# A change to a kernel

A Trainium2 kernel in raw Bass. Each change is traced through the code before it is run; then its result is given, and at the end why.

## The inputs

From the reference program:

~~~python
D_MODEL = 1024
BATCH = 1
SEQ = 1024
DEPTH = 1
DEC_BATCH = 8
DEC_SEQ = 1
PAST_LEN = 2048
PAGE_SIZE = 128
MLA_HEADS = 8
MLA_Q_RANK = 256
MLA_KV_RANK = 128
MLA_NOPE_DIM = 64
MLA_ROPE_DIM = 32
MLA_V_DIM = 64
MLA_LATENT = MLA_KV_RANK + MLA_ROPE_DIM
DIL_PATTERNS = ((128, 1), (512, 4), (2048, 16))
DIL_GROUP_HEADS = 4
DIL_HEADS = DIL_GROUP_HEADS * len(DIL_PATTERNS)
DIL_HEAD_DIM = 64
D_FF = 2816
ROPE_THETA = 10000.0
RMS_EPS = 1e-6
Q_BLOCK = 128
N_BRANCHES = 2
IN_SPLITS = (MLA_Q_RANK, MLA_KV_RANK, MLA_ROPE_DIM,
             DIL_HEADS * DIL_HEAD_DIM, DIL_HEADS * DIL_HEAD_DIM, DIL_HEADS * DIL_HEAD_DIM,
             N_BRANCHES * D_MODEL)
IN_COLS = sum(IN_SPLITS)
kernel_name = "mla_dilated_gated_macaron_step"
~~~

The reference program's inputs, by name, type and shape:

~~~text
x_prompt: float32 [1, 1024, 1024]
x_sample: float32 [8, 1, 1024]
cache_mla: float32 [1, 160, 128, 160]
cache_win0: float32 [1, 8, 128, 2, 4, 64]
cache_win1: float32 [1, 8, 512, 2, 4, 64]
cache_win2: float32 [1, 8, 2048, 2, 4, 64]
page_table: int32 [8, 16]
norm_ffn1: float32 [1, 1024]
ffn1_w_gate: float32 [1, 1024, 2816]
ffn1_w_up: float32 [1, 1024, 2816]
ffn1_w_down: float32 [1, 2816, 1024]
norm_mix: float32 [1, 1024]
w_in: float32 [1, 1024, 4768]
b_gate: float32 [1, 2048]
mla_q_norm: float32 [1, 256]
mla_kv_norm: float32 [1, 128]
mla_w_uq: float32 [1, 256, 768]
mla_w_uk: float32 [1, 128, 8, 64]
mla_w_uv: float32 [1, 128, 8, 64]
w_o_mla: float32 [1, 512, 1024]
w_o_dil: float32 [1, 256, 1024]
w_out: float32 [1, 1024, 1024]
norm_ffn2: float32 [1, 1024]
ffn2_w_gate: float32 [1, 1024, 2816]
ffn2_w_up: float32 [1, 1024, 2816]
ffn2_w_down: float32 [1, 2816, 1024]
norm_final: float32 [1024]
~~~

## The kernel

This version passes the check below. Parts that the changes do not touch are left out, as marked.

~~~python
from contextlib import ExitStack
import numpy as np
import concourse.bass as bass
from concourse import mybir
F32 = mybir.dt.float32
F32R = mybir.dt.float32r
BF16 = mybir.dt.bfloat16
U16 = mybir.dt.uint16
I32 = mybir.dt.int32
ALU = mybir.AluOpType
ACT = mybir.ActivationFunctionType
AX = mybir.AxisListType.X
P = 128
D = 1024
KD = D // P
SEQ = 1024
NS = 8
TOK = SEQ + NS
PAST = 2048
TILES = [(0, 352), (352, 352), (704, 328)]
NT = len(TILES)
TW = 352
DFF = 2816
NF = DFF // P
NPAIR = NF // 2
EPS = 1e-6
GROUPS = [(128, 1), (512, 4), (2048, 16)]
NG = 3
GH = 4
HD = 64
STRIDE = [1, 4, 8]
# ... lines 32 to 35 left out
MSCALE = float(96 ** -0.5)
DSCALE = float(HD ** -0.5)
U_FFN = 3 * NF
# ... lines 39 to 45 stand in the diff
N_UNIT = U_FFN2 + U_FFN
RING = 4
RAW = 2
UW = 1024
# ... lines 50 to 59 left out
NREC = 8
# ... lines 61 to 67 left out
def build(nc, io):
    with ExitStack() as ctx:
# ... lines 70 to 76 left out
        ones = sb("ones", [P, P])
# ... lines 78 to 80 left out
        eps = sb("eps", [P, 1])
        zero = sb("zero", [P, 1])
# ... lines 83 to 97 left out
        def at(offset, name, shape, dt=F32):
            n = 4
            for s in shape[1:]:
                n *= s
            assert offset % 32 == 0 and offset + n <= ARENA, (name, offset, n)
            return nc.alloc_sbuf_tensor_at(name, shape, dt, offset=base + offset)
        x = at(123872, "x", [P, KD, TOK])
        raw = at(156896, "raw", [P, RAW, UW])
        w_hi = at(165088, "w_hi", [P, RING, UW], F32R)
        w_lo = at(181472, "w_lo", [P, RING, UW], F32R)
        u_hi = at(0, "u_hi", [P, KD, TOK], F32R)
        u_lo = at(33024, "u_lo", [P, KD, TOK], F32R)
# ... lines 110 to 115 left out
        rstd = at(111488, "rstd", [P, TOK])
        xn = at(99072, "xn", [P, 3, TW])
        cq = at(66048, "cq", [P, 2, TOK])
# ... lines 119 to 125 stand in the diff
        rq = at(111488, "rq", [P, TOK])
        rope_c = at(115616, "rope_c", [P, TOK])
        rope_s = at(119744, "rope_s", [P, TOK])
# ... lines 129 to 176 left out
        v_g = [at(24576 * s + 16384, f"v_g{s}", [P, 8, 256]) for s in range(2)]
# ... lines 178 to 192 left out
        ps = ctx.enter_context(nc.psum_tensor("ps", [P, 8, 512], F32))
# ... lines 194 to 201 left out
        split_done = sem("split_done")
        unit_used = sem("unit_used")
# ... lines 204 to 218 left out
        down_evac = sem("down_evac")
        proj_ready = sem("proj_ready")
        act_read = sem("act_read")
        dve_read = sem("dve_read")
# ... lines 223 to 226 left out
        v_ready = sem("v_ready")
        v_evac = sem("v_evac")
        v_stored = [sem(f"v_stored{s}") for s in range(2)]
        bias_ready = sem("bias_ready")
        small_sq = sem("small_sq")
        small_ss = sem("small_ss")
        small_std = sem("small_std")
# ... lines 234 to 266 left out
        x_kept = sem("x_kept")
# ... lines 268 to 315 left out
        def tile(t):
            return slice(TILES[t][0], TILES[t][0] + TILES[t][1])
# ... lines 318 to 336 left out
        def lower(eng, V, q, t, m):
            e = KD * t + m
            eng.wait_ge(u_hi_done, 24 * q + e + 1)
            V.tensor_tensor(u_lo[:, m, tile(t)], xn[:, e % 3, 0:TILES[t][1]], u_hi[:, m, tile(t)].bitcast(F32),
                            ALU.subtract).then_inc(u_ready, 1)
        def group_tile(g, n):
            s, per = STRIDE[g], SEQ // P // STRIDE[g]
            first = n // per + (n % per) * P * s
            return slice(first, first + (P - 1) * s + 1, s)
        def prev_tile(g, n):
            return (g == 0 and n > 0) or (g == 1 and n % 2 == 1)
        def n_act_read(c, t):
            if c < 2:
                return 2 * t + c + 1
# ... lines 351 to 357 stand in the diff
        PT_GROUPS = []
        for s, (h, i) in enumerate(STEPS):
            for a in range(0, i + 1, 4):
                PT_GROUPS.append((s, a, min(4, i + 1 - a)))
# ... lines 362 to 367 stand in the diff
        DD_PARTS = {DD_LAST: range(0, 3), DD_LAST + 2: range(3, 6), DD_LAST + 4: range(6, NS)}
        DD_S = [ps[0:32, 6, 256:384], ps[0:32, 6, 384:512], ps[0:32, 7, 256:384]]
        win_in = [io["cache_win0"], io["cache_win1"], io["cache_win2"]]
        win_out = [io["win0_out"], io["win1_out"], io["win2_out"]]
        block = ctx.enter_context(nc.Block())
        @block.sync
        def _(sp):
            def load_unit(n, s):
                sp.dma_start(raw[:, s], io["wstream"][bass.ds(n, 1)].rearrange("a p c -> p (a c)")
                             ).then_inc(w_landed[s], 16)
            def shift_window(g, first, n):
                src = win_in[g][:, bass.ds(first + 1, n)].rearrange("b w k h e -> b w (k h e)")
                dst = win_out[g][:, bass.ds(first, n)].rearrange("b w k h e -> b w (k h e)")
                sp.dma_start(dst, src).then_inc(win_copied, 16)
            def load_x(t, chunks=slice(0, KD), landed=None):
                sp.dma_start(x[:, chunks, tile(t)], io["xT"].rearrange("m p t -> p m t")[:, chunks, tile(t)]
                             ).then_inc(landed or x_landed[t], 16)
            load_x(0, slice(0, KD // 2), x_first_landed)
            load_x(0, slice(KD // 2, KD))
            sp.dma_start(ones[:], io["ones"]).then_inc(norm_const_landed, 16)
            sp.dma_start(gains[:], io["gains"]).then_inc(norm_const_landed, 16)
            for n in range(RAW):
                load_unit(n, n)
            for t in range(1, NT):
                load_x(t)
            for dst, src in ((ident, "ident"), (identb.bitcast(U16), "identb"), (masks.bitcast(U16), "masks"),
                             (rope_m, "rope_m"), (rope_c, "rope_c"), (rope_s, "rope_s"), (seq_mask, "seq_mask"),
                             (pages, "pages")):
                sp.dma_start(dst[:], io[src]).then_inc(const_landed, 16)
            ROWS2, ROWS1 = 89, 73
            N2, N1 = (GROUPS[2][0] - 1) // ROWS2, (GROUPS[1][0] - 1) // ROWS1
            with sp.Fori(0, N2) as i:
                for k in range(4):
                    sp.wait_ge(split_done, 4 * i + k + 1)
                    load_unit(4 * i + (k + RAW), k % RAW)
                shift_window(2, i * ROWS2, ROWS2)
            for n in range(4 * N2 + RAW, U_MIX):
                sp.wait_ge(split_done, n - RAW + 1)
                load_unit(n, n % RAW)
                if n == 4 * N2 + RAW + 1:
                    sp.wait_ge(down_evac, 2 + 24 * NPAIR)
                    sp.dma_start(io["x_mid"], x[:].rearrange("p m t -> p (m t)")).then_inc(x_kept, 16)
            sp.wait_ge(proj_ready, 96)
            sp.dma_start(pw_raw[:], io["pairw"][0]).then_inc(pw_landed, 16)
            sp.wait_ge(const_landed, 16 * N_CONST)
            sp.wait_ge(x_kept, 16)
            sp.wait_ge(rope_add, 4 * 12)
            sp.wait_ge(split_done, U_MIX)
            for p in range(4):
                with sp.Fori(0, 2 * NPG) as j:
                    page = sp.value_load(pages[0:1, bass.ds(j + 2 * NPG * p, 1)], min_val=0,
                                         max_val=io["cache_mla"].shape[1] - 1)
                    sp.dma_start(latn[:, bass.ds(j + 2 * NPG * p, 1), :],
                                 io["cache_mla"][0, bass.ds(page, 1)].rearrange("a p c -> p a c")
                                 ).then_inc(latn_landed[p], 16)
                if p < 3:
                    sp.wait_ge(pw_split, p + 1)
                    sp.dma_start(pw_raw[:], io["pairw"][p + 1]).then_inc(pw_landed, 16)
            sp.wait_ge(om_done, 9)
            sp.dma_start(wukT[:], io["wukT"]).then_inc(dec_landed, 16)
            sp.dma_start(wuv[:], io["wuv"]).then_inc(dec_landed, 16)
# ... lines 429 to 435 stand in the diff
            for s in range(2):
                sp.wait_ge(v_stored[s], 16 * N_VST[s])
# ... lines 438 to 440 left out
            for b in range(NS):
                sp.dma_start(q_b[:, b], io["q_nat"][b:b + 1].to_broadcast([P, NG * 256])).then_inc(kvd_landed[b], 16)
# ... lines 443 to 445 left out
                if b == 1:
                    sp.wait_ge(om_done, 11)
                    for k, name in enumerate(("q_rows", "k_rows", "v_rows")):
                        sp.dma_start(u_d[:, k], io[name]).then_inc(qd_landed, 16)
                    load_group(1)
            def load_records(g):
                for k in range(NREC):
                    sp.wait_ge(rec_stored[k], 16 * (3 if g == 2 else 2))
                sp.dma_start(recs[:, g], io["rec"][g].rearrange("(n p) c -> p n c", p=P)).then_inc(recs_landed, 16)
            for s, (g, n) in enumerate(GSTEPS):
# ... lines 456 to 462 left out
                sp.dma_start(io["rec"][g][group_tile(g, n)], rec[:, s % NREC]).then_inc(rec_stored[s % NREC], 16)
# ... lines 464 to 466 left out
                if s == DD_LAST + 8:
                    for m in range(EARLY):
                        sp.dma_start(gate_a[m][:], io["gates"][m]).then_inc(ga_landed, 16)
                if s == 22:
                    for unit in (U_MIX + 2, U_MIX + 3):
                        sp.wait_ge(split_done, unit - RAW + 1)
                        load_unit(unit, unit % RAW)
            load_records(2)
            for unit in (U_MIX + 4, U_MIX + 5):
                sp.wait_ge(split_done, unit - RAW + 1)
                load_unit(unit, unit % RAW)
            sp.wait_ge(g_mulA, NT * EARLY)
            for m in range(KD):
# ... lines 480 to 486 left out
                if 2 <= m < KD - 2:
                    n = U_MIX + 4 + m
                    sp.wait_ge(split_done, n - RAW + 1)
# ... lines 490 to 492 left out
                sp.dma_start(x[:, m], io["x_mid"][:, m * TOK:(m + 1) * TOK]).then_inc(x_back, 16)
            first = U_MIX + RAW + KD
            with sp.Fori(0, N1) as i:
                for k in range(4):
                    sp.wait_ge(split_done, 4 * i + (first + k - RAW + 1))
# ... lines 498 to 502 left out
            with sp.Fori(0, n_loop) as i:
                for k in range(4):
                    sp.wait_ge(split_done, 4 * i + (first + k - RAW + 1))
                    load_unit(4 * i + (first + k), (first + k) % RAW)
            for n in range(first + 4 * n_loop, N_UNIT):
                sp.wait_ge(split_done, n - RAW + 1)
                load_unit(n, n % RAW)
            for t in range(NT):
                sp.wait_ge(xn_done, 3 * 24 + KD * (t + 1))
                sp.dma_start(io["yT"].rearrange("m p t -> p m t")[:, :, tile(t)], x[:, :, tile(t)]
                             ).then_inc(y_stored, 16)
            sp.wait_ge(y_stored, 16 * NT)
            sp.wait_ge(win_copied, 16 * (N2 + N1 + 1))
# ... lines 516 to 530 stand in the diff
            def norm_adds(q):
                for t in range(1, NT):
                    for m in range(KD):
# ... lines 534 to 538 left out
            def split_units(first, end):
                with pool.Fori(first // RING, end // RING) as i:
                    for k in range(RING):
                        split_unit(RING * i + k, k, 32 * i + 16 * (k // RAW + 1), RING * i + k - RING + 1)
            def split_straight(first, end):
                for n in range(first, end):
                    split_unit(n, n % RING, 16 * (n // RAW + 1), n - RING + 1 if n >= RING else None)
            split_straight(0, 2)
            norm_adds(0)
            split_straight(2, RING)
            norm_lowers(0)
            split_units(RING, U_PROJ + 2)
            norm_adds(1)
# ... lines 552 to 558 stand in the diff
                pool.wait_ge(vp_ready, 2 * i + 1)
                nc.gpsimd.tensor_tensor(pw_hi[:], pw_raw[:], zero[:].to_broadcast([P, PW]),
                                        ALU.add).then_inc(pw_hi_done, 1)
                pool.wait_ge(pw_hi_done, i + 1)
                nc.gpsimd.tensor_tensor(pw_lo[:], pw_raw[:], pw_hi[:].bitcast(F32),
                                        ALU.subtract).then_inc(pw_split, 1)
# ... lines 565 to 586 left out
        def _(pe):
            mm = nc.tensor.matmul
# ... lines 589 to 592 left out
            def norm(q, t):
# ... lines 594 to 596 left out
                mm(ps[:, t, 0:TILES[t][1]], ones[:], acc[:, tile(t)], start=True, stop=True).then_inc(ss_ready, 1)
            def gate_up(f, c, n, s, released, q=None):
                pe.wait_ge(split_done, n + 2)
                for t in range(NT):
                    if q is not None and t == 1:
                        norm(q, 2)
                    for j, (bank, ready) in enumerate(((t, gate_ready), (3 + t, up_ready))):
                        if not (isinstance(f, int) and f == 0):
                            pe.wait_ge(silu_done if j == 0 else h_mul, 3 * f + (t - 2))
                        for k in range(KD):
# ... lines 607 to 611 left out
                            if released and t == 0 and j == 0 and k == 0:
                                a.then_inc(unit_used, released)
                        b.then_inc(ready, 1)
            def down_block(p, par, s, j, m, t):
                pe.wait_ge(down_evac, 24 * p + (j + 1))
                for c in range(2):
# ... lines 618 to 620 left out
                    if j == 0 and c == 0:
                        a.then_inc(unit_used, 2)
                b.then_inc(down_ready, 1)
            def down(p, par, n, s):
                pe.wait_ge(split_done, n + 2)
# ... lines 626 to 629 left out
            def last_down(p, n, q):
                pe.wait_ge(split_done, n + 2)
# ... lines 632 to 653 left out
            def chunk(n, s, bank0, free, released, tiles=range(NT), at_tile=0, first=False):
                pe.wait_ge(split_done, n + 1)
                for t in tiles:
                    if free is not None:
                        free(t)
                    for k in range(KD):
# ... lines 660 to 664 left out
                        if t == at_tile and k == 0:
                            a.then_inc(unit_used, released)
                    b.then_inc(proj_ready, 1)
            for t in range(NT):
                if t == 1:
                    norm(1, 2)
                for c in range(2):
                    chunk(U_PROJ + c, (U_PROJ + c) % RING, 3 * c, None, 2 - c, (t,), 2 * c, c == 0)
            for c in range(2, N_CHUNK):
                def free(t, c=c):
                    if c - 2 < 3:
                        pe.wait_ge(act_read, n_act_read(c - 2, t))
                    elif c - 2 == 3:
                        pe.wait_ge(kr_step, 3 * t + 2)
# ... lines 679 to 716 stand in the diff
                    last.then_inc(unit_used, 1)
                if c % 4 == 3:
                    last.then_inc(snat_ready, 1)
            pe.wait_ge(snat_evac, 3)
            pe.wait_ge(small_std, 6)
            A0 = n_act_read(15, 2)
            with pe.Fori(0, 4) as i:
# ... lines 724 to 729 left out
            with pe.Fori(0, 4) as i:
                pe.wait_ge(pw_split, i + 1)
                for h in range(2):
                    for t in range(NT):
# ... lines 734 to 738 left out
                        for k in range(2):
                            cols = slice((2 * h + k) * P, (2 * h + k + 1) * P)
                            _, last = mm3(ps[:, b, 0:TILES[t][1]], pw_hi[:, cols], pw_lo[:, cols],
# ... lines 742 to 745 left out
                for c in range(2):
                    half = slice(512 * c, 512 * c + 512)
                    _, last = mm3(ps[:, 6 + c, :], pw_hi[:, 512:640], pw_lo[:, 512:640],
# ... lines 749 to 751 left out
                for n in range(8):
                    out = ps[:, 6 + n // 4, (n % 4) * P:(n % 4 + 1) * P]
                    cols = slice(n * P, n * P + P)
# ... lines 755 to 763 left out
                def scores(s):
# ... lines 765 to 767 left out
                    for a in range(0, n + 1, 4):
                        w = min(4, n + 1 - a) * P
                        bank = 2 * (s % 2) + a // 4
# ... lines 771 to 776 left out
                def transposes(s):
                    pe.wait_ge(probs_done, 16 * i + s + 2)
                    for gr in GROUP_OF[s]:
                        _, a, w = PT_GROUPS[gr]
# ... lines 781 to 904 left out
            def gscores(s):
# ... lines 906 to 912 left out
                k0 = (n - 1 if two else n) * P
# ... lines 914 to 989 left out
            for m in range(KD):
# ... lines 991 to 993 left out
                for t in range(NT):
                    j = NT * m + t
                    bank = 2 * ((j + 2) % 3)
# ... lines 997 to 1032 left out
        def _(act):
# ... lines 1034 to 1116 left out
            norm(1, lambda t, m: act.wait_ge(down_evac, 2 + 24 * NPAIR - 24 + KD * t + m + 1))
            def store_roped(c):
                g, w = divmod(c - 4, 4)
                act.wait_ge(rope_add, 4 * (c - 4) + 4)
                dst = io["q_T"] if w < 2 else io["k_T"]
                act.dma_start(dst[g, w % 2], stage[:, (c - 4) % 3, 0:SEQ]).then_inc(stored[(c - 4) % 3], 16)
            for t in range(NT):
                for c in range(2):
                    act.wait_ge(proj_ready, 2 * t + c + 1)
                    A(cq[:, c, tile(t)], ps[:, 3 * c + t, 0:TILES[t][1]], ACT.Copy).then_inc(act_read, 1)
            for c in range(2, N_CHUNK):
                if c == 3:
                    continue
                for t in range(NT):
                    w = TILES[t][1]
                    act.wait_ge(proj_ready, 3 * c + t + 1)
                    bank = 3 * (c % 2) + t
                    if c == 2:
                        A(ckv[:, tile(t)], ps[:, bank, 0:w], ACT.Copy).then_inc(act_read, 1)
                    else:
# ... lines 1137 to 1141 left out
                        for q in range(4):
                            a, b = 32 * q, 32 * (q ^ 1)
                            last = A(swapped[a:a + 32, e % 2, 0:w], ps[b:b + 32, bank, 0:w], ACT.Copy)
                        last.then_inc(act_read, 1)
# ... lines 1146 to 1178 stand in the diff
            act.wait_ge(snat_evac, 3)
            nat = samp_nat[:].rearrange("b (g w) p -> b g (w p)", g=NG)
            act.dma_start(io["q_nat"].rearrange("b (g c) -> b g c", g=NG), nat[:, :, 0:256]).then_inc(snat_stored, 16)
            for g in range(NG):
                act.dma_start(win_out[g][:, GROUPS[g][0] - 1, 0].rearrange("b h e -> b (h e)"), nat[:, g, 256:512]
                              ).then_inc(snat_stored, 16)
                for name, c in (("q_rows", 0), ("k_rows", 256)):
                    act.dma_start(io[name].rearrange("(b h) (g e) -> b g h e", h=GH, g=NG)[:, g],
                                  nat[:, g, c:c + 256].rearrange("b (h e) -> b h e", h=GH)).then_inc(snat_stored, 16)
            P0 = 3 * N_CHUNK
            A0 = n_act_read(15, 2)
            with act.Fori(0, 4) as i:
                for k in range(4):
# ... lines 1192 to 1196 left out
                    for t in range(NT):
                        w = TILES[t][1]
                        act.wait_ge(proj_ready, 12 * i + (P0 + 3 * k + t + 1))
                        A(stage[:, slot, tile(t)], ps[:, 3 * (k % 2) + t, 0:w], ACT.Sigmoid,
                          bias=bias_col[:, k % 2:k % 2 + 1]).then_inc(act_read, 1)
                    act.wait_ge(act_read, 12 * i + (A0 + 3 * k + 3))
                    act.dma_start(io["gates"][bass.ds(4 * i + k, 1)].rearrange("a p t -> p (a t)"),
                                  stage[:, slot]).then_inc(stored[slot], 16)
# ... lines 1205 to 1208 left out
            for h in range(2):
                for r in (64, 96):
                    A(kT[h][r:r + 32, 0:SEQ], kr[64:96, 0:SEQ], ACT.Copy).then_inc(kT_rope, 1)
            A(ckv_s[:], ckv[:, SEQ:TOK], ACT.Copy).then_inc(kT_rope, 1)
            A(kr_s[:], kr[64:96, SEQ:TOK], ACT.Copy).then_inc(kT_rope, 1)
# ... lines 1214 to 1219 left out
            for s in range(2):
                act.wait_ge(v_stored[s], 16 * N_VST[s])
            with act.Fori(0, 4) as i:
                for h in range(2):
                    for t in range(NT):
                        act.wait_ge(q_ready, 6 * i + (3 * h + t + 1))
                        A(qT[h][0:64, tile(t)], ps[0:64, 3 * h + t, 0:TILES[t][1]], ACT.Copy).then_inc(q_copied, 1)
# ... lines 1227 to 1231 left out
                def copy_odd(s):
                    for gr in GROUP_OF[s]:
                        if gr % 2:
                            _, a, w = PT_GROUPS[gr]
# ... lines 1236 to 1262 left out
            da.by(A(dprobs[:], ps[0:64, 0:4, :].rearrange("p a c -> p (a c)"), ACT.Exp,
                    bias=s_stat[:, 3:4], scale=MSCALE, accum_out=s_stat[:, 4:5]))
# ... lines 1265 to 1287 left out
            for s in range(24):
# ... lines 1289 to 1292 left out
                for j in range(GH):
                    last = A(gprobs[:, s % 2, 256 * j:256 * j + w],
                             ps[:, 2 * (s % 2) + j // 2, 256 * (j % 2):256 * (j % 2) + w], ACT.Exp,
                             bias=rec[:, s % NREC, 256 + j:257 + j], scale=DSCALE,
# ... lines 1297 to 1316 left out
        def _(dve):
# ... lines 1318 to 1321 left out
            def normalize(q, t, m):
# ... lines 1323 to 1329 left out
                dst = xn[:, e % 3, 0:TILES[t][1]] if q < 3 else x[:, m, tile(t)]
# ... lines 1331 to 1359 left out
            def hidden(f, c, par):
                for t in range(NT):
# ... lines 1362 to 1369 left out
                    V.tensor_tensor(h_lo[:, par, c, tile(t)], h32[:, b, 0:w], h_hi[:, par, c, tile(t)].bitcast(F32),
                                    ALU.subtract).then_inc(h_ready, 1)
            def add_down_block(p, j, m, t):
                dve.wait_ge(down_ready, 24 * p + (j + 2))
                V.scalar_tensor_tensor(x[:, m, tile(t)], ps[:, 6 + j % 2, 0:TILES[t][1]], 0.5, x[:, m, tile(t)],
                                       ALU.mult, ALU.add).then_inc(down_evac, 1)
# ... lines 1376 to 1388 left out
            dve.sem_inc(down_evac, 2)
# ... lines 1390 to 1392 left out
            for c in range(3, N_CHUNK):
                for t in range(NT):
                    w = TILES[t][1]
                    bank = 3 * (c % 2) + t
# ... lines 1397 to 1413 left out
                    V.tensor_tensor(rot[:, e % 2, 0:w], ps[:, bank, 0:w], rope_c[:, tile(t)], ALU.mult
                                    ).then_inc(dve_read, 1)
                    V.tensor_tensor(swapped[:, e % 2, 0:w], swapped[:, e % 2, 0:w], rope_s[:, tile(t)], ALU.mult
                                    ).then_inc(rope_mul, 1)
                    dve.wait_ge(dve_read, n_dve_read(c, t))
# ... lines 1419 to 1421 left out
                    s = STRIDE[g]
                    wp = min(w, SEQ - TILES[t][0])
                    i0 = TILES[t][0] // s
                    out = stage[:, slot, 0:SEQ].rearrange("p (r i) -> p r i", r=s)[:, :, i0:i0 + wp // s]
                    V.tensor_tensor(out, rot[:, e % 2, 0:wp].rearrange("p (i r) -> p r i", r=s),
                                    swapped[:, e % 2, 0:wp].rearrange("p (i r) -> p r i", r=s), ALU.add
                                    ).then_inc(rope_add, 1)
# ... lines 1429 to 1441 stand in the diff
                for t in range(NT):
                    dve.wait_ge(small_std, 3 * k + t + 1)
                    n = st.by(V.reciprocal(r[:, tile(t)], r[:, tile(t)]))
                    dve.wait_ge(small_step, n)
                    for c in range(2 if k == 0 else 1):
# ... lines 1447 to 1455 stand in the diff
            for k in range(3):
                dve.wait_ge(c_hi_done, k + 1)
                src, hi, lo = ((cq[:, k], cq_hi[:, k], cq_lo[:, k]) if k < 2 else (ckv[:], ckv_hi[:], ckv_lo[:]))
                V.tensor_tensor(lo, src, hi.bitcast(F32), ALU.subtract).then_inc(c_ready, 1)
            for s in (pT_even, o_kept, om_done):
                dve.sem_inc(s, 1)
            with dve.Fori(0, 4) as i:
                for h in range(2):
# ... lines 1464 to 1469 left out
                    V.tensor_copy(qs_all[:, bass.ds(2 * i + h, 1), :],
                                  qT[h][:, SEQ:TOK].rearrange("p (a b) -> p a b", a=1)).then_inc(qs_kept, 1)
# ... lines 1472 to 1493 left out
                def copy_even(s):
                    for gr in GROUP_OF[s]:
                        if gr % 2 == 0:
                            _, a, w = PT_GROUPS[gr]
# ... lines 1498 to 1507 left out
                for c in range(2):
# ... lines 1509 to 1513 left out
                    V.tensor_tensor(om_lo[:, bass.ds(i, 1), half], ps[:, 4 + c:5 + c, :],
                                    om_hi[:, bass.ds(i, 1), half].bitcast(F32), ALU.subtract).then_inc(om_done, 1)
# ... lines 1516 to 1662 left out
            for g in range(NG):
                last = V.tensor_tensor(wgt[:, g], dsum[:, 1], nm[g], ALU.subtract)
# ... lines 1665 to 1680 left out
            for half in range(2):
                part = slice(4 * half, 4 * half + 4)
# ... lines 1683 to 1693 left out
            for k in range(4):
                half, c = divmod(k, 2)
                dve.wait_ge(od_hi_done, k + 1)
                cols = slice(half * 512, half * 512 + 512)
# ... lines 1698 to 1707 left out
            for j in range(NT * KD):
                m, t = divmod(j, NT)
                w = TILES[t][1]
                bank = 2 * ((j + 2) % 3)
# ... lines 1712 to 1742 left out
def order(g):
    return np.arange(SEQ).reshape(-1, STRIDE[g]).T.reshape(-1)
def weight_stream(w):
    def down_cols(a, cols):
        k = a.shape[0] // P
        return a[:, cols].reshape(k, P, -1).transpose(1, 0, 2).reshape(P, -1)
    units = []
# ... lines 1750 to 1764 left out
    w_in = w["w_in"][0]
    c_kv, c_kr, c_q = 256, 384, 416
    c_k, c_v, c_g = c_q + 768, c_q + 1536, c_q + 2304
    for c in range(3):
        units.append(down_cols(w_in, slice(c * P, c * P + P)))
    kr = np.concatenate([w_in[:, c_kr:c_q], w_in[:, c_kr + 16:c_q], w_in[:, c_kr:c_kr + 16],
                         np.zeros((D, 64), w_in.dtype)], axis=1)
    units.append(down_cols(kr, slice(0, P)))
    for g in range(NG):
# ... lines 1774 to 1782 stand in the diff
    for m in range(KD):
        cols = slice(m * P, m * P + P)
        units.append(np.concatenate([down_cols(w["w_o_mla"][0], cols), down_cols(w_dil, cols),
                                     np.zeros((P, 256), w_dil.dtype)], axis=1))
    for m in range(KD):
        units.append(down_cols(w["w_out"][0], slice(m * P, m * P + P)))
# ... lines 1789 to 1801 left out
def tables():
# ... lines 1803 to 1817 left out
    f = np.float32
    return {"rope_c": rope_c.astype(f), "rope_s": rope_s.astype(f), "rope_m": rope_m.astype(f),
            "masks": bf16_bits(masks), "seq_mask": seq_mask.astype(f),
            "ident": np.eye(P, dtype=f), "ones": np.ones((P, P), f),
            "identb": bf16_bits(np.eye(P))}
SCRATCH = {
    "q_T": (NG, 2, P, SEQ), "gates": (16, P, TOK), "x_mid": (P, KD * TOK), "rec": (NG, SEQ, 264), "q_nat": (NS, NG * 256),
# ... lines 1825 to 1831 stand in the diff
    import concourse.bacc as bacc
    from concourse.bass_utils import run_bass_kernel_spmd
    w = {k: np.asarray(v) for k, v in inputs.items()}
    xs = np.concatenate([w["x_prompt"].reshape(SEQ, D), w["x_sample"].reshape(NS, D)])
    def cols(v):
# ... lines 1837 to 1852 left out
    io = {}
    for name, a in arrays.items():
        io[name] = nc.dram_tensor(f"in_{name}", a.shape, mybir.dt.from_np(a.dtype), kind="ExternalInput").ap()
    for name, shape in SCRATCH.items():
        io[name] = nc.dram_tensor(f"scratch_{name}", shape, F32, kind="Internal").ap()
    for name, shape in OUTPUTS.items():
        io[name] = nc.dram_tensor(f"out_{name}", shape, F32, kind="ExternalOutput").ap()
    build(nc, io)
    r = run_bass_kernel_spmd(nc, [{f"in_{k}": v for k, v in arrays.items()}], core_ids=[0])
    out = {name: np.asarray(r.results[0][f"out_{name}"]) for name in OUTPUTS}
    y = out["yT"].reshape(D, TOK).T
    rows = np.concatenate([out["ckv_T"], out["kr_T"]]).T
# ... lines 1865 to 1873 stand in the diff
    return (y[:SEQ].reshape(1, SEQ, D), y[SEQ:].reshape(NS, 1, D), rows[:SEQ].reshape(1, 1, SEQ, LAT),
            wins[0], wins[1], wins[2], rows[SEQ:].reshape(1, NS, 1, LAT),
            out["win0_out"][None], out["win1_out"][None], out["win2_out"][None])
~~~

## The check

Each version is built for the chip and then run in the instruction-level simulator with its race detector on. The run must end, and the outputs must be finite and agree with the reference within bounds. A version can fail by a data race, a semaphore race, a deadlock, NaN or inf, wrong values, a read of memory that it has not written, or a refusal by the build. The simulator fills memory that was never written with NaN and refuses most reads of bytes that still belong to an earlier tile.

## Change 1, to the kernel above

~~~diff
--- before.py
+++ after.py
@@ -39,7 +39,7 @@
 U_PROJ = U_FFN
 N_CHUNK = 16
 U_V = U_PROJ + N_CHUNK
-U_GATE = U_V + 2 * NG
+U_GATE = U_V + 6
 U_MIX = U_GATE + 16
 U_OUT = U_MIX + KD
 U_FFN2 = U_OUT + KD
@@ -119,7 +119,9 @@
         ckv = at(74304, "ckv", [P, TOK])
         kr = at(78432, "kr", [P, TOK])
         stage = at(82560, "stage", [P, 3, TOK])
-        v_stage = at(103296, "v_stage", [P, 2, 256])
+        v_stage = at(94944, "v_stage", [P, 2, NG * 256])
+        wv_hi = at(123872, "wv_hi", [P, 2, UW], F32R)
+        wv_lo = at(132064, "wv_lo", [P, 2, UW], F32R)
         swapped = at(105344, "swapped", [P, 2, TW])
         rot = at(108160, "rot", [P, 2, TW])
         samp_nat = at(105344, "samp_nat", [NS, 4 * NG, P])
@@ -351,7 +353,7 @@
             return 3 * (c if c < 3 else c - 1) + t + 1
         def n_dve_read(c, t):
             return 3 * (c - 4) + t + 1
-        N_VST = [sum(2 if j % 9 == 8 else 1 for j in range(s, 9 * NG, 2)) for s in range(2)]
+        N_VST = [4 + 2 * NG, 4]
         def n_rope_add(e):
             return 4 * (e // 3) + e % 3 + 1 + (e % 3 == 2)
         STEPS = [(h, i) for h in range(2) for i in range(8)]
@@ -362,6 +364,7 @@
         GROUP_OF = [[n for n, gr in enumerate(PT_GROUPS) if gr[0] == s] for s in range(16)]
         assert len(PT_GROUPS) == 24
         GSTEPS = [(g, n) for g in range(NG) for n in range(8)]
+        V_SLOT = [U_V % RING, (U_V + 1) % RING, (U_V + 2) % RING, (U_V + 3) % RING]
         def by_sequence(z):
             return z.rearrange("p (b x) -> p b x", x=136)[:, :, 0:MH].rearrange("p b h -> p h b")
         DD_N, DD_T, DD_X, DD_P, DD_LAST = 8, 9, 10, 11, 12
@@ -429,7 +432,9 @@
             def load_group(g):
                 sp.dma_start(q_g[g % 2][:], io["q_T"][g].rearrange("c p t -> p c t")).then_inc(g_landed[g % 2], 16)
                 sp.dma_start(k_g[g % 2][:], io["k_T"][g].rearrange("c p t -> p c t")).then_inc(g_landed[g % 2], 16)
-                sp.dma_start(v_g[g % 2][:], io["v_sub"][g].rearrange("(n p) c -> p n c", p=P)
+                s = STRIDE[g]
+                sp.dma_start(v_g[g % 2][:].rearrange("p (r b) c -> p r b c", r=s),
+                             io["v_nat"][:, g * 256:(g + 1) * 256].rearrange("(b p r) c -> p r b c", p=P, r=s)
                              ).then_inc(g_landed[g % 2], 16)
             for s in range(3):
                 sp.wait_ge(stored[s], 16 * 4)
@@ -516,15 +521,15 @@
             sp.wait_ge(lat_stored, 32)
         @block.gpsimd
         def _(pool):
-            def split_unit(n, s, landed, used):
+            def split_unit(n, s, landed, used, to=None):
+                hi, lo = to or (w_hi[:, s], w_lo[:, s])
                 pool.wait_ge(w_landed[s % RAW], landed)
                 if used is not None:
                     pool.wait_ge(unit_used, used)
-                nc.gpsimd.tensor_tensor(w_hi[:, s], raw[:, s % RAW], zero[:].to_broadcast([P, UW]),
+                nc.gpsimd.tensor_tensor(hi, raw[:, s % RAW], zero[:].to_broadcast([P, UW]),
                                         ALU.add).then_inc(w_hi_done, 1)
                 pool.wait_ge(w_hi_done, n + 1)
-                nc.gpsimd.tensor_tensor(w_lo[:, s], raw[:, s % RAW], w_hi[:, s].bitcast(F32),
-                                        ALU.subtract).then_inc(split_done, 1)
+                nc.gpsimd.tensor_tensor(lo, raw[:, s % RAW], hi.bitcast(F32), ALU.subtract).then_inc(split_done, 1)
             nc.gpsimd.memset(zero[:], 0.0).then_inc(cleared, 1)
             nc.gpsimd.memset(eps[:], EPS).then_inc(cleared, 1)
             pool.wait_ge(cleared, 2)
@@ -552,7 +557,15 @@
             split_straight(U_PROJ + 2, U_PROJ + 4)
             norm_lowers(1)
             split_straight(U_PROJ + 4, U_PROJ + 6)
-            split_units(U_PROJ + 6, U_MIX)
+            split_units(U_PROJ + 6, U_V - 2)
+            split_straight(U_V - 2, U_V + 3)
+            pool.wait_ge(x_kept, 16)
+            for n in (U_V + 3, U_V + 4):
+                split_unit(n, n % RING, 16 * (n // RAW + 1), None, (wv_hi[:, n - U_V - 3], wv_lo[:, n - U_V - 3]))
+            n = U_V + 5
+            split_unit(n, n % RING, 16 * (n // RAW + 1), U_V, (w_hi[:, V_SLOT[3]], w_lo[:, V_SLOT[3]]))
+            split_units(U_GATE, U_MIX)
+            assert U_GATE % RING == 0 and (U_V - 2) % RING == 0
             assert (U_PROJ + 2) % RING == 0 and U_MIX % RING == 0 and U_FFN2 % RING == 0
             with pool.Fori(0, 4) as i:
                 pool.wait_ge(pw_landed, 16 * i + 16)
@@ -679,38 +692,62 @@
                     else:
                         pe.wait_ge(dve_read, n_dve_read(c - 2, t))
                 chunk(U_PROJ + c, (U_PROJ + c) % RING, 3 * (c % 2), free, 1)
-            for g in range(NG):
-                n = U_V + 2 * g
-                s = n % RING
-                pe.wait_ge(split_done, n + 2)
-                for i in range(9):
-                    j = 9 * g + i
-                    if j >= 2:
-                        pe.wait_ge(v_evac, j - 1)
-                    cols = group_tile(g, i) if i < 8 else slice(TOK - P, TOK)
-                    out = ps[:, 6 + j % 2, 0:256]
+            def mm3_tokens(out, k, cols, wh, wl, start, stop):
+                a = mm(out, u_hi[:, k, cols], wh, start=start, stop=False)
+                mm(out, u_lo[:, k, cols], wh, start=False, stop=False)
+                return a, mm(out, u_hi[:, k, cols], wl, start=False, stop=stop)
+            for i in range(9):
+                cols = slice(i * P, i * P + P) if i < 8 else slice(TOK - P, TOK)
+                out01, out2 = ps[:, 6 + i % 2, :], ps[:, 4 + i % 2, 0:256]
+                def both(k0, k1):
+                    for k in range(k0, k1):
+                        if i == 0 and k % 2 == 0:
+                            pe.wait_ge(split_done, U_V + (k // 2 + 1 if k < 6 else 6))
+                        part = slice((k % 2) * 512, (k % 2) * 512 + 512)
+                        a, b = mm3_tokens(out01, k, cols, w_hi[:, V_SLOT[k // 2], part], w_lo[:, V_SLOT[k // 2], part],
+                                          k == 0, k == KD - 1)
+                        if i == 0 and k == 0:
+                            a.then_inc(unit_used, 1)
+                def third():
+                    if i == 0:
+                        pe.wait_ge(split_done, U_V + 5)
                     for k in range(KD):
-                        part = (s + k // 4) % RING
-                        wh = w_hi[:, part, (k % 4) * 256:(k % 4 + 1) * 256]
-                        wl = w_lo[:, part, (k % 4) * 256:(k % 4 + 1) * 256]
-                        a = mm(out, u_hi[:, k, cols], wh, start=k == 0, stop=False)
-                        mm(out, u_lo[:, k, cols], wh, start=False, stop=False)
-                        b = mm(out, u_hi[:, k, cols], wl, start=False, stop=k == KD - 1)
-                        if i == 0 and k == 0:
-                            a.then_inc(unit_used, 1 if g == 0 else 2)
-                    b.then_inc(v_ready, 1)
-                if g == 1:
+                        part = slice((k % 4) * 256, (k % 4) * 256 + 256)
+                        a, b = mm3_tokens(out2, k, cols, wv_hi[:, k // 4, part], wv_lo[:, k // 4, part],
+                                          k == 0, k == KD - 1)
+                        if i == 8 and k == 0:
+                            a.then_inc(unit_used, 4)
+                    return b
+                if i < 2:
+                    pe.wait_ge(dve_read, n_dve_read(15, i + 1))
+                else:
+                    pe.wait_ge(v_evac, i - 1)
+                if i == 0:
+                    both(0, 6)
+                    third()
+                    pe.wait_ge(split_done, U_V + 6)
+                    for k in range(6, KD):
+                        part = slice((k % 2) * 512, (k % 2) * 512 + 512)
+                        _, last = mm3_tokens(out01, k, cols, w_hi[:, V_SLOT[3], part], w_lo[:, V_SLOT[3], part],
+                                             False, k == KD - 1)
+                else:
+                    both(0, KD)
+                    last = third()
+                last.then_inc(v_ready, 1)
+                if i == 3:
                     pe.wait_ge(small_sq, 3)
-                    pe.wait_ge(dve_read, n_dve_read(15, 2))
                     for t in range(NT):
                         mm(ps[:, t, 0:TILES[t][1]], ones[:], stage[:, 0, tile(t)], start=True, stop=False)
                         mm(ps[:, t, 0:TILES[t][1]], ones[:], stage[:, 1, tile(t)], start=False, stop=True
                            ).then_inc(small_ss, 1)
-                    for t in range(NT):
-                        mm(ps[:, 3 + t, 0:TILES[t][1]], ones[:], stage[:, 2, tile(t)], start=True, stop=True
+                if i in (3, 5):
+                    for t in range(1) if i == 3 else range(1, NT):
+                        if t > 0:
+                            pe.wait_ge(small_std, t)
+                        mm(ps[:, (3, 0, 1)[t], 0:TILES[t][1]], ones[:], stage[:, 2, tile(t)], start=True, stop=True
                            ).then_inc(small_ss, 1)
             pe.wait_ge(rope_add, 4 * 12)
-            pe.wait_ge(small_std, 3)
+            pe.wait_ge(small_std, 6)
             for c in range(4 * NG):
                 last = nc.tensor.transpose(ps[0:NS, c // 4, (c % 4) * P:(c % 4 + 1) * P], samp[:, c], ident[:])
                 if c == 0:
@@ -1146,33 +1183,36 @@
                 if c >= 5:
                     store_roped(c - 1)
             store_roped(N_CHUNK - 1)
-            def store_v(j):
-                g, i = divmod(j, 9)
-                act.wait_ge(v_evac, j + 1)
+            def store_v(i):
+                act.wait_ge(v_evac, i + 1)
                 if i < 8:
-                    act.dma_start(io["v_sub"][g, i * P:(i + 1) * P], v_stage[:, j % 2]).then_inc(v_stored[j % 2], 16)
-                else:
-                    src = v_stage[120:128, j % 2]
+                    act.dma_start(io["v_nat"][i * P:(i + 1) * P], v_stage[:, i % 2]).then_inc(v_stored[i % 2], 16)
+                    return
+                for g in range(NG):
+                    src = v_stage[120:128, i % 2, g * 256:(g + 1) * 256]
                     act.dma_start(io["v_rows"].rearrange("(b h) (g e) -> b g h e", h=GH, g=NG)[:, g],
-                                  src.rearrange("b (h e) -> b h e", h=GH)).then_inc(v_stored[j % 2], 16)
+                                  src.rearrange("b (h e) -> b h e", h=GH)).then_inc(v_stored[i % 2], 16)
                     act.dma_start(win_out[g][:, GROUPS[g][0] - 1, 1].rearrange("b h e -> b (h e)"), src
-                                  ).then_inc(v_stored[j % 2], 16)
-            for j in range(9):
-                store_v(j)
+                                  ).then_inc(v_stored[i % 2], 16)
+            for i in range(2):
+                store_v(i)
             act.wait_ge(act_read, 9)
             for k in range(3):
                 act.wait_ge(stored[k], 16 * 4)
                 A(stage[:, k], cq[:, k] if k < 2 else ckv[:], ACT.Square).then_inc(small_sq, 1)
-            for j in range(9, 18):
-                store_v(j)
+            for i in range(2, 4):
+                store_v(i)
             for k in range(2):
                 for t in range(NT):
-                    act.wait_ge(small_ss, 3 * k + t + 1 if k == 0 else 6)
+                    act.wait_ge(small_ss, 3 * k + t + 1)
+                    if k == 1 and t == 0:
+                        act.wait_ge(small_ss, 6)
                     dst = rq[:, tile(t)] if k == 0 else stage[:, 0, tile(t)]
-                    A(dst, ps[:, 3 * k + t, 0:TILES[t][1]], ACT.Sqrt, bias=eps[:], scale=1.0 / (256 if k == 0 else P)
+                    bank = t if k == 0 else (3, 0, 1)[t]
+                    A(dst, ps[:, bank, 0:TILES[t][1]], ACT.Sqrt, bias=eps[:], scale=1.0 / (256 if k == 0 else P)
                       ).then_inc(small_std, 1)
-            for j in range(18, 27):
-                store_v(j)
+            for i in range(4, 9):
+                store_v(i)
             act.wait_ge(small_step, 15)
             act.dma_start(io["ckv_T"], ckv[:]).then_inc(lat_stored, 16)
             act.dma_start(io["kr_T"], kr[64:96, :]).then_inc(lat_stored, 16)
@@ -1429,13 +1469,14 @@
                     if t == NT - 1:
                         V.tensor_tensor(samp[:, c - 4], rot[:, e % 2, wp:w], swapped[:, e % 2, wp:w], ALU.add
                                         ).then_inc(rope_add, 1)
-            def keep_v(j):
-                dve.wait_ge(v_ready, j + 1)
-                if j >= 2:
-                    dve.wait_ge(v_stored[j % 2], 16 * sum(2 if q % 9 == 8 else 1 for q in range(j % 2, j, 2)))
-                V.tensor_copy(v_stage[:, j % 2], ps[:, 6 + j % 2, 0:256]).then_inc(v_evac, 1)
-            for j in range(18):
-                keep_v(j)
+            def keep_v(i):
+                dve.wait_ge(v_ready, i + 1)
+                if i >= 2:
+                    dve.wait_ge(v_stored[i % 2], 16 * (i // 2))
+                V.tensor_copy(v_stage[:, i % 2, 0:512], ps[:, 6 + i % 2, :])
+                V.tensor_copy(v_stage[:, i % 2, 512:768], ps[:, 4 + i % 2, 0:256]).then_inc(v_evac, 1)
+            for i in range(4):
+                keep_v(i)
             st = Tally(small_step)
             for k in range(2):
                 r = rq[:] if k == 0 else stage[:, 0]
@@ -1447,9 +1488,11 @@
                         z = cq[:, c, tile(t)] if k == 0 else ckv[:, tile(t)]
                         col = (G_Q if k == 0 else G_KV) + c
                         st.by(V.scalar_tensor_tensor(z, z, gains[:, col:col + 1], r[:, tile(t)], ALU.mult, ALU.mult))
-                    keep_v(18 + 3 * k + t)
-            for j in range(24, 27):
-                keep_v(j)
+                if k == 0:
+                    keep_v(4)
+                    keep_v(5)
+            for i in range(6, 9):
+                keep_v(i)
             for k in range(3):
                 dve.wait_ge(snat_ready, k + 1)
                 V.tensor_copy(samp_nat[:, 4 * k:4 * k + 4], ps[0:NS, k, :]).then_inc(snat_evac, 1)
@@ -1774,9 +1817,9 @@
         for c0 in (c_q, c_k):
             for c in range(2):
                 units.append(down_cols(w_in, slice(c0 + g * 256 + c * P, c0 + g * 256 + c * P + P)))
-    for g in range(NG):
-        v = down_cols(w_in, slice(c_v + g * 256, c_v + g * 256 + 256))
-        units += [v[:, 0:UW], v[:, UW:]]
+    v01 = down_cols(w_in, slice(c_v, c_v + 512))
+    v2 = down_cols(w_in, slice(c_v + 512, c_v + 768))
+    units += [v01[:, 0:UW], v01[:, UW:2 * UW], v01[:, 2 * UW:3 * UW], v2[:, 0:UW], v2[:, UW:], v01[:, 3 * UW:]]
     for m in range(16):
         units.append(down_cols(w_in, slice(c_g + m * P, c_g + m * P + P)))
     w_dil = w["w_o_dil"][0].reshape(GH, HD, D)[SLOT_HEAD].reshape(GH * HD, D)
@@ -1825,7 +1868,7 @@
     "q_rows": (NS * GH, NG * HD), "k_rows": (NS * GH, NG * HD), "v_rows": (NS * GH, NG * HD),
 }
 OUTPUTS = {
-    "yT": (KD, P, TOK), "k_T": (NG, 2, P, SEQ), "v_sub": (NG, SEQ, 256), "ckv_T": (P, TOK), "kr_T": (32, TOK),
+    "yT": (KD, P, TOK), "k_T": (NG, 2, P, SEQ), "v_nat": (SEQ, NG * 256), "ckv_T": (P, TOK), "kr_T": (32, TOK),
     "win0_out": (NS, 128, 2, GH, HD), "win1_out": (NS, 512, 2, GH, HD), "win2_out": (NS, 2048, 2, GH, HD),
 }
 def kernel(**inputs):
@@ -1865,9 +1908,8 @@
     wins = []
     for g, (win, _) in enumerate(GROUPS):
         k = np.empty((SEQ, 256), np.float32)
-        v = np.empty((SEQ, 256), np.float32)
         k[order(g)] = out["k_T"][g].reshape(256, SEQ).T
-        v[order(g)] = out["v_sub"][g]
+        v = out["v_nat"][:, g * 256:(g + 1) * 256]
         keep = min(win, SEQ)
         kv = np.stack([k[SEQ - keep:].reshape(keep, GH, HD), v[SEQ - keep:].reshape(keep, GH, HD)], axis=1)
         wins.append(kv[None, None])
~~~

### Trace

1. Hunks in order, with no judgement.
   - Constants: `U_GATE = U_V + 6`.
   - SBUF: `v_stage` becomes `[P, 2, 768]` at 94944. New `wv_hi` at 123872 and `wv_lo` at 132064 lie over `x`.
   - `N_VST` becomes `[10, 4]`, and `V_SLOT` is added.
   - SP `load_group`: reads `v_nat` with strided tokens instead of `v_sub`.
   - Pool: `split_unit` takes a destination. The V units get a straight schedule with `pool.wait_ge(x_kept, 16)` in it.
   - PE: nine V steps in banks 6/7 (512 columns) and 4/5 (256 columns). The small-norm sums move to steps 3 and 5, in banks 0 to 3. `small_std` is waited to 6.
   - ACT: nine `store_v` calls and new banks for Sqrt.
   - DVE: `keep_v` does two copies per step, nine steps.
   - Host: V weights reordered, `v_nat` output, window assembly.

2. Constants. `NF = 22`, so `U_PROJ = 66`, `U_V = 82`, `U_GATE = 88` and `U_MIX = 104`. The value of `U_GATE` is unchanged. `V_SLOT = [2, 3, 0, 1]`. Both kinds of assert hold: 88, 80, 68 and 104 are multiples of 4. The offsets 94944, 123872 and 132064 are multiples of 32.

3. SBUF extents. `stage` is 82560 + 3·4128 = 94944, so `v_stage` starts at its end and reaches 101088. It lies over the start of `xn` (99072). `xn` was read by the `lower` calls, whose `u_ready` feeds the projections, and `keep_v(0)` waits for V matmuls that come later on PE. What the left-out declarations put between 94944 and 101088 is not visible, so that part stays open. `wv_hi` and `wv_lo` cover 123872 to 140256, inside `x` (to 156896). The SP copy of `x` to `x_mid` must therefore finish before Pool writes them, and `pool.wait_ge(x_kept, 16)` is there for that.

4. Pool and slots.
   - `split_units(72, 80)` is followed by `split_straight(80, 85)`. Unit 84 goes to slot 0 with `used` = 81.
   - Chunk 15 is unit 81, and its first matmul brings `unit_used` to 81. That frees unit 80, so this wait closes.
   - Unit 87 goes to slot 1 with `used` = 82, met by the `i == 0 and k == 0` increment in `both`. PE reaches it after `split_done` 83, which does not need unit 87.
   - At i = 8, `then_inc(unit_used, 4)` gives 86, after all of `both(0, KD)`. Unit 88 waits for 85 and unit 89 for 86.
   - Units 90 and 91 wait for 87 and 88. The old count after the V matmuls was 82 + 2 + 2 = 86 too, so the total agrees.

5. Can the x_kept wait be met? The only printed increment is on SP, in the loop over `range(4 * N2 + RAW, U_MIX)`:
   `if n == 4 * N2 + RAW + 1:` ... `sp.dma_start(io["x_mid"], ...).then_inc(x_kept, 16)`.
   `N2 = (2048 - 1) // 89 = 23`, so `4 * N2 + RAW = 94` and the condition is n = 95.
   The `Fori(0, 23)` before it loads units 2 to 93. Each trip waits `split_done >= 4 * i + k + 1` and then loads unit 4i + k + 2.
   - First trip: wait 1, load 2.
   - i = 20, k = 3: wait 84, load 85.
   - i = 21, k = 0: wait 85, load 86.
   - i = 21, k = 1: wait 86, load 87.
   - Last, i = 22, k = 3: wait 92, load 93.
   - Straight part: n = 94 waits 93, n = 95 waits 94, and only then is `x_mid` issued.

6. The Pool side of the same moment. After `split_straight(U_V - 2, U_V + 3)` the units 0 to 84 are split, so `split_done` = 85. Pool then executes `pool.wait_ge(x_kept, 16)` before it splits unit 85. SP has loaded unit 86 on `split_done` 85 and now waits for 86. Unit 85's split is the 86th increment, and it stands behind the Pool wait. The DMA that would raise `x_kept` stands behind the SP wait and several more. Neither side moves.

7. Could another increment break the cycle? `split_done` comes from `split_unit` on Pool, which is blocked in program order. The diff has no SP hunk that moves the `x_mid` copy. Its SP hunks change only `load_group`. The later `sp.wait_ge(x_kept, 16)` counts exactly one DMA. In the old code Pool had no wait on `x_kept` among the V units, so splitting reached 94 and SP could issue the copy. PE finishes k = 0 to 5 at i = 0 and then stops at `pe.wait_ge(split_done, U_V + 5)`. DVE stops on `v_ready` 1 and ACT on `v_evac` 1. The whole machine stands.

8. PSUM in the V steps. Chunk 15 uses banks 3, 4 and 5. Step 0 takes bank 4 after `n_dve_read(15, 1)` and step 1 takes bank 5 after `n_dve_read(15, 2)`. From step 2 on, `v_evac >= i - 1` covers both banks of the pair. Step 0 interleaves groups of banks 6 and 4, and `start` clears only its own bank's written bits, as the Trainium skill's PSUM page states for the zero region. The later k = 6, 7 matmuls with start False therefore keep accumulating. 512 columns of fp32 fill exactly one bank.

9. Small norms. At step 3, `small_ss` reaches 4, with banks 0 to 2 and then 3. At step 5, bank 0 waits `small_std` 1 and bank 1 waits 2. ACT produces those from `small_ss` 1 and 2, after `store_v(3)`. Step 5 needs `v_evac` 4, given by the first four `keep_v` calls. No cycle appears here.

10. `v_stored`: slot 0 gets stores for i = 0, 2, 4, 6 plus six DMAs at i = 8, which is 10. Slot 1 gets 4. Both agree with `N_VST`, and `16 * (i // 2)` matches each reuse.

11. Layout. The host order v01 (k 0–1, 2–3, 4–5), v2 in two halves, v01 (k 6–7) matches the PE's slots. Token b·128·s + p·s + r matches `group_tile` with n = r·per + b. The V load's source is a four-dimensional DRAM pattern with contiguous 256-element rows. It keeps the partitions in dim 0 on the SBUF side.

12. Weighing. The open items are the unseen declarations around `v_stage` and the builder's handling of the four-dimensional DMA. Against them stands a cycle certain on every schedule. Pool waits `x_kept` with `split_done` at 85, while SP needs 86 to continue and 94 before it issues the DMA that raises `x_kept`. The forecast is a deadlock at the third V unit's successor, before any V result is evacuated.

Verdict before the run: it deadlocks (chance of passing: 3 in 100).

### Result

The version deadlocked.

~~~text
DeadlockException: Deadlock detected!
simulate(): machine quiescent with 44 timeline(s) still parked — deadlock:
  core 0 I-10188: parked on SemWait { wait: SyncWait { sync_type: semaphore, id: 138, ant_name: Some("v_evac"), wait_mode: sem_ge_imm, wait_value: Some(1), wait_reg: None }, receive_overhead_ns: 4 }
  core 0 I-12243: parked on SemWait { wait: SyncWait { sync_type: semaphore, id: 137, ant_name: Some("v_ready"), wait_mode: sem_ge_imm, wait_value: Some(1), wait_reg: None }, receive_overhead_ns: 7 }
  core 0 I-14040: parked on SemWait { wait: SyncWait { sync_type: semaphore, id: 110, ant_name: Some("split_done"), wait_mode: sem_ge_reg, wait_value: None, wait_reg: Some("SP_tmp_176") }, receive_overhead_ns: 0 }
  core 0 I-4156: parked on SemWait { wait: SyncWait { sync_type: semaphore, id: 110, ant_name: Some("split_done"), wait_mode: sem_ge_imm, wait_value: Some(87), wait_reg: None }, receive_overhead_ns: 29 }
[cut]
~~~

## Trying a fix

Steps 5 to 7 found it. I-4156 is PE's `U_V + 5` wait (87), I-14040 SP's register-held `split_done` wait, I-10188 and I-12243 ACT and DVE behind PE; the list is cut there. The `x_mid` copy must be issued needing at most `split_done` 85.

~~~diff
--- before.py
+++ after.py
@@ -400,15 +400,18 @@
             ROWS2, ROWS1 = 89, 73
             N2, N1 = (GROUPS[2][0] - 1) // ROWS2, (GROUPS[1][0] - 1) // ROWS1
-            with sp.Fori(0, N2) as i:
-                for k in range(4):
-                    sp.wait_ge(split_done, 4 * i + k + 1)
-                    load_unit(4 * i + (k + RAW), k % RAW)
-                shift_window(2, i * ROWS2, ROWS2)
+            KEEP = (U_V + 3) // 4
+            assert U_FFN < 4 * KEEP <= U_V + 3 and KEEP < N2
+            for lo_i, hi_i in ((0, KEEP), (KEEP, N2)):
+                with sp.Fori(lo_i, hi_i) as i:
+                    for k in range(4):
+                        sp.wait_ge(split_done, 4 * i + k + 1)
+                        load_unit(4 * i + (k + RAW), k % RAW)
+                    shift_window(2, i * ROWS2, ROWS2)
+                if lo_i == 0:
+                    sp.wait_ge(down_evac, 2 + 24 * NPAIR)
+                    sp.dma_start(io["x_mid"], x[:].rearrange("p m t -> p (m t)")).then_inc(x_kept, 16)
             for n in range(4 * N2 + RAW, U_MIX):
                 sp.wait_ge(split_done, n - RAW + 1)
                 load_unit(n, n % RAW)
-                if n == 4 * N2 + RAW + 1:
-                    sp.wait_ge(down_evac, 2 + 24 * NPAIR)
-                    sp.dma_start(io["x_mid"], x[:].rearrange("p m t -> p (m t)")).then_inc(x_kept, 16)
             sp.wait_ge(proj_ready, 96)
             sp.dma_start(pw_raw[:], io["pairw"][0]).then_inc(pw_landed, 16)
~~~

`KEEP` is 21, so SP waits for `split_done` 84 at most, loads unit 85 and issues `x_mid`; Pool reaches 85 without it. `down_evac` 266 is due before the projections end. Loads, window shifts and the single `x_kept` increment keep their counts. What remains is what the deadlock hid: left-out tiles around `v_stage` or under `wv_hi` and `wv_lo`, and the four-dimensional `v_nat` load. Those weigh moderately against a pass. Chance of passing: 77 in 100.

The patched version passed the check.

The run confirms that issuing the `x_mid` copy after unit 85's load removes the wait cycle; the patched version was not run on a chip. The patch cures the fault. The copy still precedes every write of `wv_hi` and `wv_lo`, and the change stays whole. The copy now stands ahead of unit 86's load on SP. The ACT queue, which already issues DMAs, might carry the copy instead; that was not tried.

## Why change 1 failed

A wait closes only if the increment it counts can be issued without progress by the waiting engine past that wait. The rule comes from the code's semaphore counts. The kernel before the change had the same late copy, but kept no V weights over `x`, and Pool had no `x_kept` wait among the V units, so splitting reached 94. A chip would hang on the same waits (not run).

The trace in hindsight. The forecast was right. Steps 5 and 6 decided it, and step 7 holds. Step 3 left the bytes under `v_stage` open because declarations are left out. The patched version keeps that layout and the strided V load of step 11, so the simulator accepts both; the deadlocked run itself settled neither.

To carry over. When a change adds a wait to the engine that feeds a weight stream, find the one increment that meets it, and check that the queue issuing it does not first wait for units the blocked engine has yet to split.
